# A change to a kernel

A Trainium2 kernel in Tile. Each change is traced through the code before it is run; then its result is given, and at the end why.

## The inputs

From the reference program:

~~~python
D_MODEL = 2048
BATCH = 1
SEQ = 256
DEPTH = 1
D_MIX = D_MODEL
HEAD_DIM = 64
NSA_HEADS = 16
NSA_KV_GROUPS = 2
NSA_REP = NSA_HEADS // NSA_KV_GROUPS
NSA_WIDTH = NSA_HEADS * HEAD_DIM
KV_WIDTH = NSA_KV_GROUPS * HEAD_DIM
CMP_BLOCK = 32
CMP_STRIDE = 16
CMP_HIDDEN = 256
SEL_BLOCK = 64
SEL_TOPK = 16
WINDOW = 512
Q_BLOCK = 128
FORCED_SCORE = 1.0e4
SSM_WIDTH = D_MIX - NSA_WIDTH
SSM_HEADDIM = 64
SSM_HEADS = SSM_WIDTH // SSM_HEADDIM
SSM_GROUPS = 4
SSM_REP = SSM_HEADS // SSM_GROUPS
SSM_STATE = 128
CONV_WIDTH = 4
CHUNK = 256
XBC_WIDTH = SSM_WIDTH + 2 * SSM_GROUPS * SSM_STATE
ROPE_THETA = 500000.0
ROT_DIM = HEAD_DIM // 4
N_EXPERT_GROUPS = 4
EXPERTS_PER_GROUP = 8
N_EXPERTS = N_EXPERT_GROUPS * EXPERTS_PER_GROUP
EXPERT_TOPK = 2
D_EXPERT = 512
MOE_BLOCK = 128
DEEPNORM_ALPHA = (2 * DEPTH) ** 0.25
DEEPNORM_BETA = (8 * DEPTH) ** -0.25
NORM_EPS = 1e-5
PROJ_WIDTHS = (NSA_WIDTH, 6 * KV_WIDTH, 3 * NSA_HEADS, SSM_WIDTH, XBC_WIDTH, SSM_HEADS)
~~~

The reference program's inputs, by name, type and shape:

~~~text
x: float32 [1, 256, 2048]
positions: int32 [1, 256]
w_in: float32 [1, 2048, 4928]
cmp_k_pe: float32 [1, 32, 64]
cmp_k_w1: float32 [1, 2048, 256]
cmp_k_b1: float32 [1, 256]
cmp_k_w2: float32 [1, 256, 64]
cmp_v_pe: float32 [1, 32, 64]
cmp_v_w1: float32 [1, 2048, 256]
cmp_v_b1: float32 [1, 256]
cmp_v_w2: float32 [1, 256, 64]
conv_w: float32 [1, 4, 1, 2048]
conv_b: float32 [1, 2048]
dt_bias: float32 [1, 16]
a_log: float32 [1, 16]
d_skip: float32 [1, 16]
ssm_norm_w: float32 [1, 1024]
w_out: float32 [1, 2048, 2048]
ln1_g: float32 [1, 2048]
ln1_b: float32 [1, 2048]
w_router_group: float32 [1, 2048, 4]
b_router_group: float32 [1, 4]
w_router_expert: float32 [1, 2048, 32]
b_router_expert: float32 [1, 32]
w_gate: float32 [1, 32, 2048, 512]
w_up: float32 [1, 32, 2048, 512]
w_down: float32 [1, 32, 512, 2048]
ln2_g: float32 [1, 2048]
ln2_b: float32 [1, 2048]
~~~

## The kernel

This version passes the check below. Parts that the changes do not touch are left out, as marked.

~~~python
import math
from contextlib import ExitStack
import numpy as np
import concourse.bass as bass
import concourse.tile as tile
from concourse import mybir
from concourse._compat import with_exitstack
F32 = mybir.dt.float32
F32R = mybir.dt.float32r
BF16 = mybir.dt.bfloat16
I32 = mybir.dt.int32
AF = mybir.ActivationFunctionType
OP = mybir.AluOpType
X = mybir.AxisListType.X
PSUM = bass.MemoryType.PSUM
P = 128
T = 256
D = 2048
KT = D // P
NEG = -1.0e30
ALPHA = 2.0 ** 0.25
EPS = 1e-5
TINY = float(np.finfo(np.float32).tiny)
INV_FREQ = (np.float32(500000.0) ** (-np.arange(0, 16, 2, dtype=np.float32) / np.float32(16))).astype(np.float32)
# ... lines 25 to 27 left out
MAGIC = 12582912.0
NE = 32
CAP = 64
FE = 512
NBLK = 7
RAW = (0, 1, 2, 3)
SPLIT = ((4, 5), (6, 7), (8, 9))
XT_HI, XT_LO = (10, 11), (12, 13)
QS = (14, 15)
KS = 16
YN_HI, YN_LO = 17, 18
XBC = (19, 20)
XTOK = (19, 20)
EARLY, CMP = 16, 19
CW1 = ((14, 15), (17, 18))
KHL, QHL = 20, (17, 20)
DXS, U2, ZS = 14, 15, 16
YS_HI, YS_LO = 10, 11
ACC = (12, 13)
HP = (17, 18)
RT = 19
XGS = 19
RING = (20, 14, 16, 15, 21, 22, 23, 0, 1, 2, 3, 8, 9, 4, 5, 6, 7, 10, 11) + ACC
WORK = 23
OVER = (4, 5, 6, 7)
def bcast_rows(ap, n=P):
    return bass.AP(tensor=ap.tensor, offset=ap.offset, ap=[[0, n]] + [list(d) for d in ap.ap])
@with_exitstack
def block_kernel(ctx: ExitStack, tc: tile.TileContext, I: dict, out: bass.AP):
    nc = tc.nc
    pe, dve, act, pool = nc.tensor, nc.vector, nc.scalar, nc.gpsimd
    consts = ctx.enter_context(tc.tile_pool(name="consts", bufs=1))
    big = ctx.enter_context(tc.tile_pool(name="big", bufs=1))
    ps = ctx.enter_context(tc.tile_pool(name="ps", bufs=1, space=PSUM))
    ctx.enter_context(tc.manual_schedule())
    BANKS = {"acc": 3, "s": 2, "t": 2, "o": 1}
    def bank(tag, name, dt=F32):
        return ps.tile([P, 512], dt, name=name, tag=tag, bufs=BANKS[tag])
    extra = {}
    def slot(i, name, dt=F32):
        if i > 20:
            return extra[0].tile([P, 2048], dt, name=name, tag=f"s{i}")
        return big.tile([P, 2048], dt, name=name, tag=f"s{i}")
    def f(ap):
        return ap.bitcast(F32)
    w_in, w_out = I["w_in"][0], I["w_out"][0]
    x_tok = [slot(XTOK[a], f"xtok{a}") for a in range(2)]
    def load_x(c):
        for a in range(2):
            nc.sync.dma_start(x_tok[a][:, c * 512:(c + 1) * 512], I["x"][0][a * P:(a + 1) * P, c * 512:(c + 1) * 512])
    early = slot(EARLY, "early")
    w_gd = early[:, :KT * 64].rearrange("p (k c) -> p k c", c=64)
    ident = consts.tile([P, P], F32, name="ident")
# ... lines 81 to 84 left out
    fr = fctx.enter_context(tc.tile_pool(name="front", bufs=1))
    wk = fctx.enter_context(tc.tile_pool(name="fwork", bufs=2))
# ... lines 87 to 90 left out
    pos_i = fr.tile([P, 2], I32, name="pos_i")
    nc.scalar.dma_start(pos_i, I["positions"][0].rearrange("(a p) -> p a", p=P))
    posc_i = fr.tile([16, 1], I32, name="posc_i")
# ... lines 94 to 96 left out
    dtb = fr.tile([P, 16], F32, name="dtb")
    nega = fr.tile([P, 16], F32, name="nega")
    dsk = fr.tile([P, 16], F32, name="dsk")
    cw2v = fr.tile([P, 2, 64], F32, name="cw2v")
    off, at = {}, 0
# ... lines 102 to 104 left out
    def load_gd(c):
        r = slice(512 * c, 512 * (c + 1))
        nc.sync.dma_start(w_gd[:, 4 * c:4 * c + 4, 0:48], w_in[r, 1792:1840].rearrange("(k p) c -> p k c", p=P))
        nc.sync.dma_start(w_gd[:, 4 * c:4 * c + 4, 48:64], w_in[r, 4912:4928].rearrange("(k p) c -> p k c", p=P))
    def load_small():
        for n, r in rows:
            a = I[n]
            nc.gpsimd.dma_start(prm[off[n]:off[n] + r, :], bass.AP(tensor=a.tensor, offset=a.offset, ap=[[P, r], [1, P]]))
        nc.gpsimd.dma_start(dtb, bcast_rows(I["dt_bias"][0]))
        nc.gpsimd.dma_start(nega, bcast_rows(I["a_log"][0]))
    def load_small2():
        for j, n in enumerate(("ln1_g", "ln1_b")):
            nc.sync.dma_start(prm2[16 * j:16 * j + 16, :], I[n][0].rearrange("(k p) -> k p", p=P))
            nc.sync.dma_start(ln1[:, j], I[n][0].rearrange("(p k) -> p k", p=P))
        nc.sync.dma_start(cw2v, I["cmp_v_w2"][0].rearrange("(k p) c -> p k c", p=P))
        nc.sync.dma_start(dsk, bcast_rows(I["d_skip"][0]))
    identb = fr.tile([P, P], BF16, name="identb")
    identr = fr.tile([P, P], F32R, name="identr")
    maskb = fr.tile([P, P], BF16, name="maskb")
    dve.memset(maskb, 0.0)
    pool.affine_select(maskb, maskb, pattern=[[-1, P]], compare_op=OP.is_ge, fill=NEG, base=0,
                       channel_multiplier=1)
    sel = early[:, 1568:1696].rearrange("p (j c) -> p j c", j=2)
# ... lines 128 to 131 left out
    tri = fr.tile([P, T], F32, name="tri")
    dve.memset(tri, 1.0)
    pool.affine_select(tri, tri, pattern=[[1, T]], compare_op=OP.is_ge, fill=0.0, base=0,
                       channel_multiplier=-1)
    cm01 = fr.tile([P, 2, 16], F32, name="cm01")
    dve.memset(cm01, 1.0)
    pool.affine_select(cm01, cm01, pattern=[[P, 2], [-16, 16]], compare_op=OP.is_ge, fill=0.0, base=-31,
                       channel_multiplier=1)
    blockm = fr.tile([P, 8], F32, name="blockm")
    dve.memset(blockm, 1.0)
    pool.affine_select(blockm, blockm, pattern=[[-16, 8]], compare_op=OP.is_ge, fill=0.0, base=0,
                       channel_multiplier=1)
    pool.affine_select(blockm, blockm, pattern=[[16, 8]], compare_op=OP.is_ge, fill=0.0, base=15,
                       channel_multiplier=-1)
    oh2 = early[:64, 1408:1440].rearrange("p (j c) -> p j c", j=2)
# ... lines 147 to 157 left out
    ones = consts.tile([P, P], F32, name="ones")
    dve.memset(ones, 1.0)
    onesb = consts.tile([P, P], BF16, name="onesb")
    dve.memset(onesb, 1.0)
    strictb = consts.tile([P, P], BF16, name="strictb")
    dve.memset(strictb, 1.0)
    pool.affine_select(strictb, strictb, pattern=[[1, P]], compare_op=OP.is_gt, fill=0.0, base=0,
                       channel_multiplier=-1)
    epsc = consts.tile([P, 1], F32, name="epsc")
    dve.memset(epsc, EPS)
    slots = consts.tile([P, P], F32, name="slots")
    pool.iota(slots, pattern=[[1, P]], base=1, channel_multiplier=0, allow_small_or_imprecise_dtypes=True)
    desc = consts.tile([P, NE], F32, name="desc")
    pool.iota(desc, pattern=[[-1, NE]], base=NE, channel_multiplier=0, allow_small_or_imprecise_dtypes=True)
    bi = consts.tile([P, 8], F32, name="bi")
    pool.iota(bi, pattern=[[1, 8]], base=0, channel_multiplier=0, allow_small_or_imprecise_dtypes=True)
    ln1 = consts.tile([P, 2, KT], F32, name="ln1")
    dve.tensor_copy(identb, ident)
    dve.tensor_copy(identr, ident)
    cmneg = fr.tile([P, 2, 16], F32, name="cmneg")
    dve.tensor_scalar(cmneg, cm01, -1.0, -NEG, op0=OP.add, op1=OP.mult)
    ohr = fr.tile([64, 16], F32R, name="ohr")
# ... lines 180 to 184 left out
    NP = len(pieces)
    raws, splits = {}, {}
    def load(i):
        if i >= NP:
            return
        n, c0, w, k4 = pieces[i]
        src = w_out if n[0] == "o" else w_in
        cols = 256 if n == "a" else 512
        t = slot(RAW[i % 4], f"raw{i}").rearrange("p (k c) -> p k c", k=4)[:, :, :cols]
        nc.sync.dma_start(t, src[k4 * 512:(k4 + 1) * 512, c0:c0 + cols].rearrange("(k p) c -> p k c", p=P))
        raws[i] = t
# ... lines 196 to 219 left out
    def x_t(c):
        for a in range(2):
            pt = bank("t", "p_xt")
            for k in range(4):
                pe.transpose(pt[:, k * P:(k + 1) * P], x_tok[a][:, (4 * c + k) * P:(4 * c + k + 1) * P], ident)
            ptv = pt.rearrange("p (k t) -> p k t", k=4)
            k0 = 4 * (c % 2)
            hi = xh[c // 2][:, k0:k0 + 4, a * P:(a + 1) * P]
            act.copy(hi, ptv)
            dve.tensor_tensor(xl[c // 2][:, k0:k0 + 4, a * P:(a + 1) * P], ptv, f(hi), op=OP.subtract)
    cw1 = []
    def load_cw1(j):
        kv, h = j // 2, j % 2
        src = I["cmp_k_w1" if kv == 0 else "cmp_v_w1"][0].rearrange("(k p) c -> p k c", p=P)
        if h == 0:
            cw1.append([slot(s, "cw1").rearrange("p (k c) -> p k c", c=256) for s in CW1[kv]])
        nc.sync.dma_start(cw1[kv][h], src[:, 8 * h:8 * h + 8])
    pcol = fr.tile([P, 156], F32, name="pcol")
    cs = fr.tile([P, 2, 2, 8], F32, name="cs")
    csc = fr.tile([16, 1, 2, 8], F32, name="csc")
    def params():
        p_prm = bank("t", "p_prm")
        pe.transpose(p_prm[:, :124], prm, ident[:124, :124])
        dve.tensor_copy(pcol[:, :124], p_prm[:, :124])
    def params2():
        p_prm = bank("t", "p_prm2")
        pe.transpose(p_prm[:, :32], prm2, ident[:32, :32])
        dve.tensor_copy(pcol[:, 124:156], p_prm[:, :32])
    def rope_table(tab, pos, n, cols, name):
        pf = fr.tile([n, cols, 1], F32, name=name + "_pf")
        dve.tensor_copy(pf[:, :, 0], pos)
        ang = fr.tile([n, cols, 2, 8], F32, name=name + "_ang")
        for j in range(8):
            dve.tensor_scalar(ang[:, :, :, j], pf.to_broadcast([n, cols, 2]), float(INV_FREQ[j]), None, op0=OP.mult)
        k = fr.tile([n, cols, 2, 8], F32, name=name + "_k")
# ... lines 255 to 265 left out
    def rope(dst, src, cos, sin, tmp):
        x1, x2 = src[..., 0:8], src[..., 8:16]
        dve.tensor_mul(tmp[..., 0:8], x2, sin)
        dve.tensor_mul(tmp[..., 8:16], x1, sin)
        dve.tensor_mul(dst[..., 0:8], x1, cos)
        dve.tensor_mul(dst[..., 8:16], x2, cos)
        dve.tensor_sub(dst[..., 0:8], dst[..., 0:8], tmp[..., 0:8])
        dve.tensor_add(dst[..., 8:16], dst[..., 8:16], tmp[..., 8:16])
    pacc = {}
    yh, yl = {}, {}
    def xk(tl, kt):
        return tl[kt // 8][:, kt % 8]
# ... lines 278 to 317 left out
    def half_done(i, n, last):
        split(i + 2, 1)
        if last:
            evac(n, 0, pacc[n][0])
        for fn, args in mid.get(i, []):
            fn(*args)
    cmp_ = {}
    gates = fr.tile([P, 2, 16, 3], F32, name="gates")
    dt = fr.tile([P, 2, 16], F32, name="dt")
    v_sb = fr.tile([P, 2, 2, P], F32, name="v_sb")
# ... lines 328 to 330 left out
    acc = {}
    stats = {}
    def conv(q4, b, p):
        cw0, cb0 = off["conv_w"], off["conv_b"]
        col = lambda r, ct: pcol[:, r + ct:r + ct + 1]
        cts = [4 * q4 + 2 * b + j for j in range(2)]
        src = [p[:, j * T:(j + 1) * T] for j in range(2)]
        dst = [xbc[q4 // 2][:, ct % 8] for ct in cts]
        for j in range(2):
            act.activation(dst[j], src[j], AF.Identity, scale=col(cw0 + 48, cts[j]), bias=col(cb0, cts[j]))
        for s in (1, 2, 3):
            for j in range(2):
                dve.scalar_tensor_tensor(dst[j][:, s:], src[j][:, :T - s], col(cw0 + 16 * (3 - s), cts[j]),
                                         dst[j][:, s:], op0=OP.mult, op1=OP.add)
    def evac_q(n, a, pq):
        p = pq.rearrange("p (h d) -> p h d", d=64)
        if a == 0:
            qhl[n] = slot(QHL[int(n[1])], "qhl", F32R).rearrange("p (a h u d) -> p a h u d", a=2, h=8, u=2)
        qr = wk.tile([P, 8, 64], F32, name="qr", tag="w2")
        act.activation(qr, p, AF.Copy, scale=0.125)
        tmp = wk.tile([P, 8, 16], F32, name="qrt")
        src = wk.tile([P, 8, 16], F32, name="qrs")
        dve.tensor_scalar(src, p[:, :, 0:16], 0.125, None, op0=OP.mult)
        rope(qr, src, cs[:, a, 0:1, :].to_broadcast([P, 8, 8]), cs[:, a, 1:2, :].to_broadcast([P, 8, 8]), tmp)
        qrs[n, a] = qr
    def split_q(n, a):
        qr, qh = qrs.pop((n, a)), qhl[n][:, a]
        act.copy(qh[:, :, 0], qr)
        dve.tensor_tensor(qh[:, :, 1], qr, f(qh[:, :, 0]), op=OP.subtract)
    def evac(n, a, pb):
# ... lines 361 to 368 left out
        elif n == "kv":
# ... lines 370 to 373 left out
            kr = wk.tile([P, 2, 2, 64], F32, name="kr", tag="w2")
            act.copy(kr, pk)
            dve.tensor_copy(v_sb[:, a], p[:, :, 1, :])
            tmp = wk.tile([P, 2, 2, 16], F32, name="krt", tag="qrt")
# ... lines 378 to 404 left out
    dta = fr.tile([P, 2, 16], F32, name="dta")
    nacs = fr.tile([P, 2, 16], F32, name="nacs")
    acr = fr.tile([64, T], F32R, name="acr")
    def gates_dt():
# ... lines 409 to 412 left out
        dneg = fr.tile([P, 2, 16], F32, name="dneg")
# ... lines 414 to 423 left out
    def decay_sums():
# ... lines 425 to 433 left out
        zero = wk.tile([64, T], F32, name="zero", tag="w1")
# ... lines 435 to 439 left out
    kcr = fr.tile([P, 2, 2, 16], F32R, name="kcr")
# ... lines 441 to 458 left out
    def cmp_hidden():
        ph = bank("t", "p_hid")[:, :256]
        for i in range(8):
            for kv in range(2):
                for j in range(2):
                    q = 32 * (2 * kv + j)
                    pe.matmul(ph[q:q + 32], kb[kv][:, 2 * i + j].rearrange("p g c -> p (g c)"),
                              cw1[kv][i // 4][:, (2 * i + j) % 8], start=(i == 0), stop=(i == 7),
                              skip_group_check=True)
        hs = wk.tile([P, 256], F32, name="hs", tag="w1")
        act.copy(hs, ph)
        cmp_[1] = hs
    def cmp_gelu():
# ... lines 472 to 476 left out
        for kv in range(2):
            b0 = off["cmp_k_b1" if kv == 0 else "cmp_v_b1"]
            ht = fr.tile([P, 2, 2, 16], F32, name=f"hidT{kv}")
# ... lines 480 to 484 left out
    def cmp_keys():
# ... lines 486 to 492 left out
        tmpc = fr.tile([16, 2, 16], F32, name="kct")
# ... lines 494 to 497 left out
    def cmp_keys_t():
        kc2 = cmp_[2]
        pkt = bank("t", "p_kct")[:, :32].rearrange("p (g c) -> p g c", g=2)
        for g in range(2):
            pe.transpose(pkt[:, g], kc2[:, g].rearrange("p u d -> p (u d)"), ident[:16, :16])
        dve.tensor_copy(kcr[:, :, 0], pkt)
        dve.tensor_tensor(kcr[:, :, 1], pkt, f(kcr[:, :, 0]), op=OP.subtract)
    vcb, pcT = {}, {}
    def cmp_values_rep(g):
        vcb["rep"] = wk.tile([P, 2, 8, 16], F32, name="rep", tag="w1")
        dve.tensor_copy(vcb["rep"], hidT[1][:, :, g, None, :].to_broadcast([P, 2, 8, 16]))
    def cmp_values(g):
        rep = vcb.pop("rep")
        vcb[g] = fr.tile([P, 8, 64], F32, name=f"vcb{g}")
        pvc = bank("t", "p_vc")[:, :64]
        for m in range(2):
            pe.matmul(pvc, rep[:, m].rearrange("p r c -> p (r c)"), cw2v[:, m], start=(m == 0), stop=(m == 1))
        dve.tensor_tensor(vcb[g], pvc[:, None, :].to_broadcast([P, 8, 64]),
                          blockm[:, :, None].to_broadcast([P, 8, 64]), op=OP.mult)
    ks_ = {}
    qs = {}
    def keys_t(a):
        if a == 0:
            ks_[0] = slot(KS, "kst", F32R).rearrange("p (h y g t) -> p h y g t", h=2, y=2, g=2)
        for h in range(2):
            pt = bank("t", "p_kt", F32R)
            for j in range(4):
                pe.transpose(pt[:, j * P:(j + 1) * P], khl[0][:, a, h, j].rearrange("p u d -> p (u d)"), identr)
            (act.copy if h else dve.tensor_copy)(
                ks_[0][:, h, :, :, a * P:(a + 1) * P], f(pt).rearrange("p (y g t) -> p y g t", y=2, g=2))
    def queries_t(half, a):
        if a == 0:
            qs[half] = slot(QS[half], f"qs{half}", F32R).rearrange("p (h t) -> p h t", t=T)
        for j in range(2):
            pt = bank("t", "p_qt", F32R)
            for h in range(4):
                pe.transpose(pt[:, h * P:(h + 1) * P], qhl[f"q{half}"][:, a, 4 * j + h].rearrange("p u d -> p (u d)"),
                             identr)
            (act.copy if j else dve.tensor_copy)(
                qs[half][:, 4 * j:4 * j + 4, a * P:(a + 1) * P], f(pt).rearrange("p (h t) -> p h t", h=4))
    def cmp_scores(g):
        for a in range(2):
            psc = bank("t", "p_sc")[:, :256].rearrange("p (h u c) -> p h u c", h=8, u=2)
            for h in range(8):
                pe.matmul(psc[:, h], qs[g][:, h, a * P:(a + 1) * P], kcr[:, g].rearrange("p u c -> p (u c)"),
                          start=True, stop=True)
            sc = wk.tile([P, 8, 16], F32, name="sc")
            dve.tensor_tensor(sc, psc[:, :, 0], cmneg[:, a, None, :].to_broadcast([P, 8, 16]), op=OP.add)
            dve.tensor_tensor(sc, sc, psc[:, :, 1], op=OP.add)
            scs[g, a] = sc
    def cmp_softmax(g, a):
        sc = scs[g, a]
        mx = wk.tile([P, 8], F32, name="scm")
# ... lines 551 to 554 left out
        sm = wk.tile([P, 8], F32, name="scs")
# ... lines 556 to 561 left out
    def cmp_probs_t(g):
        pt = bank("t", "p_pct")
        for a in range(2):
            pe.transpose(pt[:, a * P:(a + 1) * P], scs[g, a].rearrange("p h c -> p (h c)"), ident)
        pcT[g] = fr.tile([P, T], F32, name="pcT")
        act.copy(pcT[g], pt[:, :T])
    PR, PT = {}, {}
    def scores(h):
        g, hh = h // 8, h % 8
        pr = wk.tile([P, 2, 2, T], F32, name="pr")
        nm = wk.tile([P, 2, 2], F32, name="nm")
        sm = wk.tile([P, 2, 2], F32, name="sm")
# ... lines 574 to 591 left out
    def probs_t(h):
        pr = PR.pop(h)
        PT[h] = wk.tile([P, 2, 384], F32, name="pT")
        for y in range(2):
            pt = bank("t", "p_pt")[:, :384]
            pe.transpose(pt[:, 0:P], pr[:, 0, y, 0:P], ident)
            pe.transpose(pt[:, P:2 * P], pr[:, 1, y, 0:P], ident)
            pe.transpose(pt[:, 2 * P:3 * P], pr[:, 1, y, P:2 * P], ident)
            (act.copy if y else dve.tensor_copy)(PT[h][:, y], pt)
# ... lines 601 to 618 left out
    def xbc_silu(h):
        v = xbc[h].rearrange("p c t -> p (c t)")
        act.activation(v, v, AF.Silu)
    def xs_t(j, a):
        if j == 0 and a == 0:
            ssm["dxs"] = slot(DXS, "dxs").rearrange("p (a h d) -> p a h d", a=2, d=64)
        pt = bank("t", "p_xs")
        for i in range(4):
            pe.transpose(pt[:, i * P:(i + 1) * P], xbc[0][:, 4 * j + i, a * P:(a + 1) * P], ident)
        dve.tensor_tensor(ssm["dxs"][:, a, 8 * j:8 * j + 8], pt.rearrange("p (h d) -> p h d", d=64),
                          dt[:, a, 8 * j:8 * j + 8, None].to_broadcast([P, 8, 64]), op=OP.mult)
    def decays(i):
        g = i // 2
        if i % 2 == 0:
# ... lines 633 to 635 left out
            cbm = wk.tile([P, 384], F32, name="cbm", tag="pT")
# ... lines 637 to 643 left out
        dc = wk.tile([P, 2, 384], F32, name="dc", tag="pr")
# ... lines 645 to 656 left out
        py = bank("o", "p_y")[:, :T]
# ... lines 658 to 667 left out
    def z_silu(h):
        z = zs_[0][:, 4 * h:4 * h + 4].rearrange("p c t -> p (c t)")
        act.activation(z, z, AF.Silu)
    def gate_z(g):
        u = ssm["u2"][:, 2 * g:2 * g + 2]
        dve.tensor_mul(u, u, zs_[0][:, 2 * g:2 * g + 2])
    def norm_squares(g):
        u2 = ssm["u2"]
        if g == 0:
            yh["1"] = slot(YS_HI, "ys_hi", F32R).rearrange("p (c t) -> p c t", t=T)
            yl["1"] = slot(YS_LO, "ys_lo", F32R).rearrange("p (c t) -> p c t", t=T)
        ssm["sq", g] = wk.tile([P, 2, T], F32, name="sq", tag="w2")
        act.activation(ssm["sq", g], u2[:, 2 * g:2 * g + 2], AF.Square)
    def norm_var(g):
        sq = ssm.pop(("sq", g))
        pv = bank("t", "p_var")[:, :T]
        for n in range(2):
            pe.matmul(pv, ones, sq[:, n], start=(n == 0), stop=(n == 1))
        rs = wk.tile([P, T], F32, name="rs", tag="w1")
        act.activation(rs, pv, AF.Sqrt, scale=1.0 / 256.0, bias=epsc)
        ssm["rs", g] = rs
    def group_norm(g):
        u2 = ssm["u2"]
        rs = ssm.pop(("rs", g))
        dve.reciprocal(rs, rs)
        nw0 = off["ssm_norm_w"]
        for i in (2 * g, 2 * g + 1):
            dve.scalar_tensor_tensor(u2[:, i], u2[:, i], pcol[:, nw0 + i:nw0 + i + 1], rs, op0=OP.mult, op1=OP.mult)
    def norm_split(g):
        s = slice(2 * g, 2 * g + 2)
        act.copy(yh["1"][:, s], ssm["u2"][:, s])
        dve.tensor_tensor(yl["1"][:, s], ssm["u2"][:, s], f(yh["1"][:, s]), op=OP.subtract)
    def reload_x():
        for a in range(2):
            acc[a] = slot(ACC[a], f"acc{a}")
            nc.sync.dma_start(acc[a], I["x"][0][a * P:(a + 1) * P])
            stats[a] = consts.tile([P, 4, 6], F32, name=f"st{a}")
# ... lines 705 to 718 left out
    def router_weights():
        tmp = wk.tile([P, KT, 36], F32, name="rtt", tag="pr")
        dve.tensor_add(rt["sel"], ident[:, 0:36], ident[:, 64:100])
        pool.tensor_tensor(tmp, rt["w"], pcol[:, 140:156, None].to_broadcast([P, KT, 36]), op=OP.mult)
        dve.tensor_reduce(rt["bw"][:, 1], tmp.rearrange("p k c -> p c k"), axis=X, op=OP.add)
        pool.tensor_tensor(rt["w"], rt["w"], pcol[:, 124:140, None].to_broadcast([P, KT, 36]), op=OP.mult)
        dve.tensor_reduce(rt["bw"][:, 0], rt["w"].rearrange("p k c -> p c k"), axis=X, op=OP.add)
    def router_sums():
        pw = bank("t", "p_rw")[:, :72]
        pe.matmul(pw, ones, rt["bw"].rearrange("p v c -> p (v c)"), start=True, stop=True)
        dve.tensor_scalar(rt["cw"][:, 0], pw[:, :36], -1.0, None, op0=OP.mult)
        dve.tensor_tensor(rt["cw"][:, 1], pw[:, 36:], rt["b"], op=OP.add)
    def sums_t(c, a):
        pt = bank("t", "p_at")
        for k in range(4):
            pe.transpose(pt[:, k * P:(k + 1) * P], acc[a][:, c * 512 + k * P:c * 512 + (k + 1) * P], ident)
        act.copy(rt["at"][a], pt.rearrange("p (k t) -> p k t", k=4))
    def router(c, a):
        for k in range(4):
            pe.matmul(rt["lg"][:, a], rt["at"][a][:, k], rt["w"][:, 4 * c + k], start=False, stop=(k == 3),
                      skip_group_check=True)
    def router_t(c):
        if c == 0:
            rt["lt"] = bank("s", "p_lt")[:, :T]
        for k2, a, u in [(k2, a, u) for k2 in (0, 2) for a in range(2) for u in range(2)]:
            k = k2 + u
            pe.matmul(rt["lt"][64 * u:64 * u + 36, a * P:(a + 1) * P], rt["w"][:, 4 * c + k], rt["at"][a][:, k],
                      start=(c == 0 and k < 2 and a == 0), stop=(c == 2 and k > 1), skip_group_check=True)
    def router_back():
        lt = rt["lts"]
        dve.memset(lt, 0.0)
        for u in range(2):
            r = slice(64 * u, 64 * u + 36)
            (act.copy if u else dve.tensor_copy)(lt[r], rt["lt"][r])
    def router_sum():
        rt["lg"] = bank("s", "p_lg")[:, :72].rearrange("p (a c) -> p a c", a=2)
        for a in range(2):
            pe.matmul(rt["lg"][:, a], rt["lts"][:, a * P:(a + 1) * P], rt["sel"], start=(a == 0), stop=False,
                      skip_group_check=True)
    fill, mid = {}, {}
    def at_mid(i, fn, *args):
        mid.setdefault(i, []).append((fn, args))
    def at_piece(i, fn, *args):
        fill.setdefault(i, []).append((fn, args))
    at_mid(0, x_t, 2)
    at_mid(1, x_t, 3)
# ... lines 765 to 818 left out
    for g in range(4):
# ... lines 820 to 822 left out
        at_piece(43 + g, group_norm, g)
        at_mid(45 + g if g < 3 else 47, norm_split, g)
    at_piece(44, load_router)
    at_piece(46, router_weights)
    at_mid(48, router_sums)
    for c in range(3):
        for a in range(2):
            at_mid(50 + 2 * c, sums_t, c, a)
        at_piece(50 + 2 * c, router_t, c)
    at_piece(54, router_back)
    at_mid(55, router_sum)
    wgate, wup, wdown = I["w_gate"][0], I["w_up"][0], I["w_down"][0]
    LASTP = NE // 2 - 1
    DOWN = [(c, 512 * c, 512) for c in range(4)]
    DOWN_LAST = DOWN[:3] + [(3, 1536, 256), (3, 1792, 256)]
    items = []
    for pr in range(NE // 2):
        gu = [(nm, src, 2 * pr + u, q) for nm, src in (("g", wgate), ("u", wup)) for q in range(4) for u in range(2)]
        dn = [("d", wdown, 2 * pr + u, (lo, w)) for c, lo, w in (DOWN_LAST if pr == LASTP else DOWN) for u in range(2)]
        items += gu[:14] + dn[:5] + gu[14:] + dn[5:] if pr == 0 else gu + dn
    items += [("row", "ln2_g"), ("row", "ln2_b")]
    ring = {"next": 0, "tiles": {}, "free": list(RING)}
    def ring_load(n=1):
        for it in items[ring["next"]:ring["next"] + n]:
            at = ring["free"].pop(0)
            t = slot(at, "w" + it[0])
            if it[0] == "row":
                nc.sync.dma_start(t, bcast_rows(I[it[1]][0]))
                ring["tiles"][it] = t, at
                continue
            nm, src, e, q = it
            if nm == "d":
                lo, w = q
                t = t[:, :4 * w].rearrange("p (f d) -> p f d", f=4)
                nc.sync.dma_start(t, src[e].rearrange("(p f) d -> p f d", p=P)[:, :, lo:lo + w])
            else:
                nc.sync.dma_start(t, src[e].rearrange("(p q k) f -> p q (k f)", p=P, q=4)[:, q])
                t = t.rearrange("p (k f) -> p k f", f=FE)
            ring["tiles"][nm, e, q] = t, at
        ring["next"] += n
    def ring_take(*key):
        t, at = ring["tiles"].pop(key)
        if at not in ACC and at != WORK:
            ring["free"].append(at)
        return t
    def ring_fill():
        ring_load(len(ring["free"]))
    x_t(0)
    split(0)
# ... lines 872 to 874 left out
    for i in range(NP):
        split(i + 2, 0)
        mm(i)
        for fn, args in fill.get(i, []):
            fn(*args)
        if i == 44:
            ring_load(3)
        if i == 48:
            fctx.close()
            extra[0] = ctx.enter_context(tc.tile_pool(name="extra", bufs=1))
            mo = ctx.enter_context(tc.tile_pool(name="moe", bufs=1))
            mw = ctx.enter_context(tc.tile_pool(name="mwork", bufs=1))
            gb1 = mo.tile([8, 512], F32, name="gb1")
            for j, n in enumerate(("ln1_g", "ln1_b")):
                nc.sync.dma_start(gb1[4 * j:4 * j + 4], I[n][0].rearrange("(c d) -> c d", c=4))
            ring_load(4)
    ring_load(len(RING) - 9)
    hpm = {a: slot(HP[a], f"hp{a}").rearrange("p (k q) -> p k q", q=P) for a in range(2)}
    def norm_stats(a, st):
        mv = mo.tile([P, 2], F32, name=f"mv{a}")
        dve.bn_aggr(mv, st)
        rstd = mo.tile([P, 1], F32, name=f"rstd{a}")
        act.activation(rstd, mv[:, 1:2], AF.Sqrt, bias=epsc)
        dve.reciprocal(rstd, rstd)
        return mv, rstd
    lg = mo.tile([P, 2, 36], F32, name="lg")
# ... lines 901 to 903 left out
    alid = mo.tile([8, 8], F32, name="alid")
# ... lines 905 to 907 left out
    hv = [hpm[a].rearrange("p k q -> p q k") for a in range(2)]
    av = [acc[a].rearrange("p (q k) -> p q k", k=KT) for a in range(2)]
    for a in range(2):
        mv, rstd = ms[a]
        nmr = mo.tile([P, 1], F32, name=f"nmr{a}")
        dve.scalar_tensor_tensor(nmr, mv[:, 0:1], -1.0, rstd, op0=OP.mult, op1=OP.mult)
        ms[a] += (nmr,)
    for a in range(2):
        dve.scalar_tensor_tensor(lg[:, a], rt["cw"][:, 0], ms[a][0][:, 0:1], rt["lg"][:, a], op0=OP.mult, op1=OP.add)
    for a in range(2):
        dve.scalar_tensor_tensor(lg[:, a], lg[:, a], ms[a][1], rt["cw"][:, 1], op0=OP.mult, op1=OP.add)
    for c in range(4):
        for a in range(2):
            mv, rstd, nmr = ms[a]
            act.activation(hv[a][:, :, 4 * c:4 * c + 4], av[a][:, :, 4 * c:4 * c + 4], AF.Identity, scale=rstd, bias=nmr)
    RES = {}
    def res_rows(j, tag="acc"):
        RES[j] = bank(tag, "p_row")
        pe.matmul(RES[j], alid[:, j:j + 1].to_broadcast([8, P]), gb1, start=True, stop=True)
    res_rows(0)
    def residual(j):
        p = RES.pop(j)
        c = j % 4
        for a in range(2):
            s = slice(512 * c, 512 * c + 512)
            if j == 0:
                acc[a] = slot(ACC[a], f"sum{a}")
            if j < 4:
                dve.tensor_tensor(acc[a][:, s].rearrange("p (q k) -> p q k", k=KT),
                                  hpm[a].rearrange("p k q -> p q k")[:, 32 * c:32 * c + 32],
                                  p.rearrange("p (q k) -> p q k", k=KT), op=OP.mult)
            else:
                dve.tensor_tensor(acc[a][:, s], acc[a][:, s], p, op=OP.add)
    def small_t(name, shape, dt_=F32):
        return mo.tile([P] + list(shape), dt_, name=name)
    mg = small_t("mg", [2])
    dve.reduce_max(mg, lg[:, :, 0:4], axis=X)
    key4 = small_t("key4", [2, 4])
    for a in range(2):
        dve.scalar_tensor_tensor(key4[:, a], lg[:, a, 0:4], mg[:, a:a + 1], desc[:, :4], op0=OP.is_equal, op1=OP.mult)
    kg = small_t("kg", [2])
    dve.reduce_max(kg, key4, axis=X)
    dve.tensor_tensor(key4, key4, kg[:, :, None].to_broadcast([P, 2, 4]), op=OP.not_equal)
    el = small_t("el", [2, NE])
    for a in range(2):
        dve.scalar_tensor_tensor(el[:, a].rearrange("p (g e) -> p g e", g=4), key4[:, a, :, None].to_broadcast([P, 4, 8]),
                                 NEG, lg[:, a, 4:36].rearrange("p (g e) -> p g e", g=4), op0=OP.mult, op1=OP.add)
    dve.tensor_scalar(alid[:, 1:], ident[:8, 1:8], ALPHA, None, op0=OP.mult)
    res_rows(1)
    top = small_t("top", [2, 8])
    key = small_t("key", [2, NE])
    above = small_t("above", [2, NE])
    topk = small_t("topk", [2, 8])
    Mb = small_t("Mb", [2, NE], BF16)
    for a in range(2):
        dve.max(top[:, a], el[:, a])
    for a in range(2):
        dve.scalar_tensor_tensor(key[:, a], el[:, a], top[:, a, 1:2], desc, op0=OP.is_ge, op1=OP.mult)
        dve.tensor_scalar(above[:, a], el[:, a], top[:, a, 1:2], 64.0, op0=OP.is_gt, op1=OP.mult)
    dve.tensor_add(key, key, above)
    for a in range(2):
        dve.max(topk[:, a], key[:, a])
    for a in range(2):
        dve.tensor_scalar(Mb[:, a], key[:, a], topk[:, a, 1:2], None, op0=OP.is_ge)
    prk = bank("s", "p_rk")[:, :96].rearrange("p (a e) -> p a e", a=3)
    pe.matmul(prk[:, 0], strictb, Mb[:, 0], start=True, stop=True)
    pe.matmul(prk[:, 1], onesb, Mb[:, 0], start=True, stop=False)
    pe.matmul(prk[:, 1], strictb, Mb[:, 1], start=False, stop=True)
    pe.matmul(prk[:, 2], onesb, Mb[:, 0], start=True, stop=False)
    pe.matmul(prk[:, 2], onesb, Mb[:, 1], start=False, stop=True)
    R = small_t("R", [2, NE])
    dve.scalar_tensor_tensor(R, prk[:, 0:2], 1.0, Mb, op0=OP.add, op1=OP.mult)
    SEL, SW = {}, {}
    def one_hots(pr):
        S = mw.tile([P, 2, P], F32, name="S", bufs=2)
        dve.tensor_tensor(S.rearrange("p a (u s) -> p a u s", u=2), slots[:, None, None, :CAP].to_broadcast([P, 2, 2, CAP]),
                          R[:, :, 2 * pr:2 * pr + 2, None].to_broadcast([P, 2, 2, CAP]), op=OP.is_equal)
        SEL[pr] = S
    def gather(dst, S, c):
        pg = bank("t", "p_g")
        for k in range(4):
            for a in range(2):
                pe.matmul(pg[:, k * P:(k + 1) * P], hpm[a][:, 4 * c + k], S[:, a], start=(a == 0), stop=(a == 1))
        for k in range(4):
            kk = 4 * c + k
            if c % 2:
                act.activation(dst[:, kk], pg[:, k * P:(k + 1) * P], AF.Identity, scale=ln1[:, 0, kk:kk + 1],
                               bias=ln1[:, 1, kk:kk + 1])
            else:
                dve.tensor_scalar(dst[:, kk], pg[:, k * P:(k + 1) * P], ln1[:, 0, kk:kk + 1],
                                  ln1[:, 1, kk:kk + 1], op0=OP.mult, op1=OP.add)
    def weights_t(pr):
        S = SEL.pop(pr)
        for a in range(2):
            for u in range(2):
                s = slice(64 * u, 64 * u + 64)
                dve.tensor_scalar(S[:, a, s], S[:, a, s], wt[:, a, 2 * pr + u:2 * pr + u + 1], None, op0=OP.mult)
        pt = bank("o", "p_sw")[:, :T]
        for a in range(2):
            pe.transpose(pt[:, a * P:(a + 1) * P], S[:, a], ident)
        swT = mw.tile([P, T], F32, name="swT")
        act.copy(swT, pt)
        SW[pr] = swT
    def combine(swT, ys, lo, w, fin=None):
        s = slice(lo, lo + w)
        for a in range(2):
            pc = bank("acc", "p_co")[:, :w]
            pe.matmul(pc, swT[:, a * P:(a + 1) * P], ys, start=True, stop=True)
            dve.tensor_add(acc[a][:, s], acc[a][:, s], pc)
            if fin:
                for h in range(lo, lo + w, 256):
                    dve.bn_stats(fin[a][:, h // 256], acc[a][:, h:h + 256])
    def hidden(pg, pu):
        am, aT = WK[0][:, 0:512], WK[0][:, 512:1024].rearrange("p (q s) -> p q s", q=4)
        act.activation(am, pg, AF.Silu)
        dve.tensor_mul(am, am, pu)
        yield
        pt = bank("o", "p_ht")
        for q in range(4):
            pe.transpose(pt[:, q * P:(q + 1) * P], am[:, q::4], ident)
        act.copy(aT, pt.rearrange("p (q s) -> p q s", q=4))
        yield aT
    WK = {}
    wt = small_t("wt", [2, NE])
    cnt = small_t("cnt", [NE])
    def weights():
        eg = small_t("eg", [2, 4])
        dve.tensor_tensor(eg, lg[:, :, 0:4], mg[:, :, None].to_broadcast([P, 2, 4]), op=OP.subtract)
        act.activation(eg, eg, AF.Exp)
        r2 = small_t("r2", [2])
        dve.tensor_sub(r2, top[:, :, 1], top[:, :, 0])
        act.activation(r2, r2, AF.Exp)
        gg = small_t("gg", [2])
        dve.reduce_sum(gg, eg, axis=X)
        wa = small_t("wa", [2])
        dve.tensor_scalar(wa, r2, 1.0, None, op0=OP.add)
        dve.tensor_mul(wa, wa, gg)
        dve.reciprocal(wa, wa)
        wb = small_t("wb", [2])
        dve.tensor_mul(wb, wa, r2)
        dve.tensor_sub(wa, wa, wb)
        for a in range(2):
            dve.tensor_scalar(wt[:, a], el[:, a], top[:, a, 0:1], wa[:, a:a + 1], op0=OP.is_equal, op1=OP.mult)
            dve.scalar_tensor_tensor(wt[:, a], wt[:, a], wb[:, a:a + 1], Mb[:, a], op0=OP.add, op1=OP.mult)
    tabi = small_t("tabi", [9], I32)
    ind = small_t("ind", [8, NE])
    base = small_t("base", [8])
    def block_table():
        nb = small_t("nb", [NE])
        nb2 = small_t("nb2", [NE])
        dve.tensor_scalar(nb, cnt, float(CAP) + 0.5, None, op0=OP.is_gt)
        dve.tensor_scalar(nb2, cnt, float(CAP + P) + 0.5, None, op0=OP.is_gt)
        dve.tensor_add(nb, nb, nb2)
        dve.memset(nb2, 0.0)
        end = small_t("end", [NE])
        dve.tensor_tensor_scan(end, nb, nb2, 0.0, op0=OP.add, op1=OP.add)
        beg = small_t("beg", [NE])
        dve.tensor_sub(beg, end, nb)
        tmp = small_t("indt", [8, NE])
        bib = bi[:, :, None].to_broadcast([P, 8, NE])
        dve.tensor_tensor(ind, beg[:, None, :].to_broadcast([P, 8, NE]), bib, op=OP.is_le)
        dve.tensor_tensor(tmp, end[:, None, :].to_broadcast([P, 8, NE]), bib, op=OP.is_gt)
        dve.tensor_mul(ind, ind, tmp)
        tab = small_t("tab", [9])
        dve.tensor_tensor(tmp, ind, desc[:, None, :].to_broadcast([P, 8, NE]), op=OP.mult)
        dve.reduce_max(tab[:, 0:8], tmp, axis=X)
        dve.tensor_scalar(tab[:, 0:8], tab[:, 0:8], -1.0, float(NE), op0=OP.mult, op1=OP.add)
        dve.tensor_scalar(tab[:, 0:8], tab[:, 0:8], float(NE - 1), None, op0=OP.min)
        dve.tensor_copy(tab[:, 8:9], end[:, NE - 1:NE])
        dve.tensor_copy(tabi, tab)
        dve.tensor_tensor(tmp, ind, beg[:, None, :].to_broadcast([P, 8, NE]), op=OP.mult)
        dve.reduce_sum(base, tmp, axis=X)
        dve.tensor_sub(base, bi, base)
        dve.tensor_scalar(base, base, float(P), float(CAP), op0=OP.mult, op1=OP.add)
    st2 = {a: mo.tile([P, 8, 6], F32, name=f"st2{a}") for a in range(2)}
    one_hots(0)
    dve.tensor_copy(cnt, prk[:, 2])
    xg = slot(XGS, "xg").rearrange("p (k s) -> p k s", s=P)
    gather(xg, SEL[0], 0)
    gather(xg, SEL[0], 1)
    ring_fill()
    besides = {(0, "g", 0): [(gather, xg, SEL[0], 2)], (0, "g", 1): [(gather, xg, SEL[0], 3)],
               (0, "u", 0): [(weights,)],
               (1, "g", 0): [(res_rows, 4), (res_rows, 5)],
               (1, "g", 1): [(residual, 4), (residual, 5), (res_rows, 6), (res_rows, 7)],
               (1, "g", 2): [(residual, 6), (residual, 7)],
               (1, "u", 0): [(block_table,)]}
    for pr in range(NE // 2):
        pg, pu = bank("s", "p_gate"), bank("s", "p_up")
        for nm, pp in (("g", pg), ("u", pu)):
            for q in range(4):
                tl = [ring_take(nm, 2 * pr + u, q) for u in range(2)]
                for k in range(4):
                    kk = 4 * q + k
                    for u in range(2):
                        pe.matmul(pp[64 * u:64 * u + 64, :], xg[:, kk, 64 * u:64 * u + 64], tl[u][:, k],
                                  start=(kk == 0), stop=(kk == KT - 1), skip_group_check=True)
                ring_fill()
                for fn, *args in besides.get((pr, nm, q), []):
                    fn(*args)
        if pr < LASTP:
            one_hots(pr + 1)
        if pr == 0:
            WK[0] = slot(WORK, "work")
        hid = hidden(pg, pu)
        next(hid)
        if pr < LASTP:
            xg = slot(XGS, "xg").rearrange("p (k s) -> p k s", s=P)
            gather(xg, SEL[pr + 1], 0)
            gather(xg, SEL[pr + 1], 1)
        if pr == 0:
            residual(0)
            residual(1)
        aT = next(hid)
        weights_t(pr)
        late = None
        for i, (c, lo, w) in enumerate(DOWN_LAST if pr == LASTP else DOWN):
            tl = [ring_take("d", 2 * pr + u, (lo, w)) for u in range(2)]
            py = bank("acc", "p_dn")[:, :w]
            for q in range(4):
                for u in range(2):
                    pe.matmul(py[64 * u:64 * u + 64, :], aT[:, q, 64 * u:64 * u + 64], tl[u][:, q], start=(q == 0),
                              stop=(q == 3), skip_group_check=True)
            ring_fill()
            ys = WK[0][:, 1024 + 512 * (i % 2):1024 + 512 * (i % 2) + w]
            act.copy(ys, py)
            if pr < LASTP and c < 2:
                gather(xg, SEL[pr + 1], c + 2)
            if pr == 0 and c in (0, 1):
                res_rows(c + 2)
                residual(c + 2)
            if late:
                combine(*late)
            late = (SW[pr], ys, lo, w, st2 if pr == LASTP else None)
        combine(*late)
        SW.pop(pr)
    nblk = nc.values_load(tabi[0:1, 8:9], min_val=0, max_val=NBLK)
    ov = mw
    with tc.For_i(0, nblk, 1) as b:
        e = nc.values_load(tabi[0:1, bass.ds(b, 1)], engines=[mybir.EngineType.SP], min_val=0, max_val=NE - 1)
        indb = ov.tile([P, NE], F32, name="indb")
        dve.tensor_copy(indb, ind[:, bass.ds(b, 1), :].rearrange("p o e -> p (o e)"))
        baseb = ov.tile([P, 1], F32, name="baseb")
        dve.tensor_copy(baseb, base[:, bass.ds(b, 1)])
        S = ov.tile([P, 2, P], F32, name="oS", tag="S", bufs=2)
        rs = ov.tile([P, 2, 2], F32, name="ors")
        for a in range(2):
            t1 = ov.tile([P, NE], F32, name="ot1")
# ... lines 1156 to 1160 left out
            dve.tensor_scalar(S[:, a], slots, rs[:, a, 0:1], None, op0=OP.is_equal)
        xg = slot(XGS, "oxg").rearrange("p (k s) -> p k s", s=P)
        for c in range(4):
            gather(xg, S, c)
        for a in range(2):
            dve.tensor_scalar(S[:, a], S[:, a], rs[:, a, 1:2], None, op0=OP.mult)
# ... lines 1167 to 1169 left out
        swT = ov.tile([P, T], F32, name="oswT", tag="swT")
# ... lines 1171 to 1173 left out
        for src, pp in ((wgate, pg), (wup, pu)):
            for q in range(4):
                t = slot(OVER[n % 4], "w_o")
                n += 1
                nc.sync.dma_start(t, src[bass.ds(e, 1)].rearrange("o (p q k) f -> p (o q) (k f)", p=P, q=4)[:, q])
                t = t.rearrange("p (k f) -> p k f", f=FE)
                for k in range(4):
                    kk = 4 * q + k
                    pe.matmul(pp, xg[:, kk], t[:, k], start=(kk == 0), stop=(kk == KT - 1))
        hid = hidden(pg, pu)
        next(hid)
        aT = next(hid)
        for c in range(4):
            t = slot(OVER[n % 4], "w_o").rearrange("p (f d) -> p f d", f=4)
            n += 1
            nc.sync.dma_start(t, wdown[bass.ds(e, 1)].rearrange("o (p f) d -> p (o f) d", p=P)[:, :, c * 512:(c + 1) * 512])
            py = bank("acc", "p_dn")
            for q in range(4):
                pe.matmul(py, aT[:, q], t[:, q], start=(q == 0), stop=(q == 3))
            ys = WK[0][:, 1024 + 512 * (c % 2):1536 + 512 * (c % 2)]
            act.copy(ys, py)
            combine(swT, ys, 512 * c, 512, st2)
    gb = [ring["tiles"].pop(("row", n))[0] for n in ("ln2_g", "ln2_b")]
    mv = small_t("mv2", [2, 2])
    for a in range(2):
        dve.bn_aggr(mv[:, a], st2[a])
    rstd = small_t("rstd2", [2])
    act.activation(rstd, mv[:, :, 1], AF.Sqrt, bias=epsc)
    dve.reciprocal(rstd, rstd)
    nmr = small_t("nmr2", [2])
    dve.scalar_tensor_tensor(nmr, mv[:, :, 0], -1.0, rstd, op0=OP.mult, op1=OP.mult)
    units = [(a, slice(c * 512, (c + 1) * 512)) for a in range(2) for c in range(4)]
    for i, (a, s) in enumerate(units):
        if i % 2 == 0:
            continue
        act.activation(acc[a][:, s], acc[a][:, s], AF.Identity, scale=rstd[:, a:a + 1], bias=nmr[:, a:a + 1])
    for i in (0, 1, 3, 2, 5, 4, 7, 6):
        a, s = units[i]
        v = acc[a][:, s]
        if i % 2 == 0:
            dve.scalar_tensor_tensor(v, v, mv[:, a, 0:1], gb[0][:, s], op0=OP.subtract, op1=OP.mult)
            dve.scalar_tensor_tensor(v, v, rstd[:, a:a + 1], gb[1][:, s], op0=OP.mult, op1=OP.add)
        else:
            dve.tensor_mul(v, v, gb[0][:, s])
            pool.tensor_tensor(v, v, gb[1][:, s], op=OP.add)
        nc.sync.dma_start(out[0][a * P:(a + 1) * P, s], v)
_INS = ['x', 'positions', 'w_in', 'cmp_k_pe', 'cmp_k_w1', 'cmp_k_b1', 'cmp_k_w2', 'cmp_v_pe', 'cmp_v_w1',
        'cmp_v_b1', 'cmp_v_w2', 'conv_w', 'conv_b', 'dt_bias', 'a_log', 'd_skip', 'ssm_norm_w', 'w_out', 'ln1_g',
        'ln1_b', 'w_router_group', 'b_router_group', 'w_router_expert', 'b_router_expert', 'w_gate', 'w_up',
        'w_down', 'ln2_g', 'ln2_b']
def kernel(**inputs):
    import concourse.bacc as bacc
    from concourse.bass_utils import run_bass_kernel_spmd
    nc = bacc.Bacc("TRN2", target_bir_lowering=False, num_devices=1)
    arrays, aps = {}, {}
    for name in _INS:
        a = np.ascontiguousarray(inputs[name])
        arrays["in_" + name] = a
        aps[name] = nc.dram_tensor("in_" + name, a.shape, mybir.dt.from_np(a.dtype), kind="ExternalInput").ap()
    out = nc.dram_tensor("out", (1, T, D), F32, kind="ExternalOutput").ap()
# ... lines 1234 to 1238 left out
~~~

## The check

Each version is built for the chip and then run in the instruction-level simulator with its race detector on. The run must end, and the outputs must be finite and agree with the reference within bounds. A version can fail by a data race, a semaphore race, a deadlock, NaN or inf, wrong values, a read of memory that it has not written, or a refusal by the build. The simulator fills memory that was never written with NaN and refuses most reads of bytes that still belong to an earlier tile. Tile gives a tile its slot at its first write; tiles of one tag take their slots in the order in which the code first writes them, while other ready work may be reordered; a deadlock over slots is found when the kernel is built.

## Change 1, to the kernel above

~~~diff
--- before.py
+++ after.py
@@ -834,7 +834,7 @@
     wgate, wup, wdown = I["w_gate"][0], I["w_up"][0], I["w_down"][0]
     LASTP = NE // 2 - 1
     DOWN = [(c, 512 * c, 512) for c in range(4)]
-    DOWN_LAST = DOWN[:3] + [(3, 1536, 256), (3, 1792, 256)]
+    DOWN_LAST = [(c // 2, 256 * c, 256) for c in range(8)]
     items = []
     for pr in range(NE // 2):
         gu = [(nm, src, 2 * pr + u, q) for nm, src in (("g", wgate), ("u", wup)) for q in range(4) for u in range(2)]
@@ -887,6 +887,8 @@
             gb1 = mo.tile([8, 512], F32, name="gb1")
             for j, n in enumerate(("ln1_g", "ln1_b")):
                 nc.sync.dma_start(gb1[4 * j:4 * j + 4], I[n][0].rearrange("(c d) -> c d", c=4))
+            descf = mo.tile([P, NE], F32, name="descf")
+            dve.tensor_scalar(descf, desc, 1.0 / 64.0, None, op0=OP.mult)
             ring_load(4)
     ring_load(len(RING) - 9)
     hpm = {a: slot(HP[a], f"hp{a}").rearrange("p (k q) -> p k q", q=P) for a in range(2)}
@@ -956,15 +958,14 @@
     res_rows(1)
     top = small_t("top", [2, 8])
     key = small_t("key", [2, NE])
-    above = small_t("above", [2, NE])
     topk = small_t("topk", [2, 8])
     Mb = small_t("Mb", [2, NE], BF16)
     for a in range(2):
         dve.max(top[:, a], el[:, a])
     for a in range(2):
-        dve.scalar_tensor_tensor(key[:, a], el[:, a], top[:, a, 1:2], desc, op0=OP.is_ge, op1=OP.mult)
-        dve.tensor_scalar(above[:, a], el[:, a], top[:, a, 1:2], 64.0, op0=OP.is_gt, op1=OP.mult)
-    dve.tensor_add(key, key, above)
+        dve.scalar_tensor_tensor(key[:, a], el[:, a], top[:, a, 1:2], descf, op0=OP.is_ge, op1=OP.mult)
+    for a in range(2):
+        dve.scalar_tensor_tensor(key[:, a], el[:, a], top[:, a, 1:2], key[:, a], op0=OP.is_gt, op1=OP.add)
     for a in range(2):
         dve.max(topk[:, a], key[:, a])
     for a in range(2):
@@ -1084,14 +1085,13 @@
     dve.tensor_copy(cnt, prk[:, 2])
     xg = slot(XGS, "xg").rearrange("p (k s) -> p k s", s=P)
     gather(xg, SEL[0], 0)
-    gather(xg, SEL[0], 1)
     ring_fill()
-    besides = {(0, "g", 0): [(gather, xg, SEL[0], 2)], (0, "g", 1): [(gather, xg, SEL[0], 3)],
+    besides = {(0, "g", 0): [(gather, xg, SEL[0], 1), (gather, xg, SEL[0], 2)], (0, "g", 1): [(gather, xg, SEL[0], 3)],
                (0, "u", 0): [(weights,)],
                (1, "g", 0): [(res_rows, 4), (res_rows, 5)],
                (1, "g", 1): [(residual, 4), (residual, 5), (res_rows, 6), (res_rows, 7)],
                (1, "g", 2): [(residual, 6), (residual, 7)],
-               (1, "u", 0): [(block_table,)]}
+               (1, "u", 0): [(block_table,)], (LASTP, "u", 0): [(weights_t, LASTP)]}
     for pr in range(NE // 2):
         pg, pu = bank("s", "p_gate"), bank("s", "p_up")
         for nm, pp in (("g", pg), ("u", pu)):
@@ -1119,7 +1119,8 @@
             residual(0)
             residual(1)
         aT = next(hid)
-        weights_t(pr)
+        if pr < LASTP:
+            weights_t(pr)
         late = None
         for i, (c, lo, w) in enumerate(DOWN_LAST if pr == LASTP else DOWN):
             tl = [ring_take("d", 2 * pr + u, (lo, w)) for u in range(2)]
@@ -1207,16 +1208,25 @@
         if i % 2 == 0:
             continue
         act.activation(acc[a][:, s], acc[a][:, s], AF.Identity, scale=rstd[:, a:a + 1], bias=nmr[:, a:a + 1])
-    for i in (0, 1, 3, 2, 5, 4, 7, 6):
+    def scaled(i):
         a, s = units[i]
         v = acc[a][:, s]
         if i % 2 == 0:
             dve.scalar_tensor_tensor(v, v, mv[:, a, 0:1], gb[0][:, s], op0=OP.subtract, op1=OP.mult)
+        else:
+            dve.tensor_mul(v, v, gb[0][:, s])
+    def shifted(i):
+        a, s = units[i]
+        v = acc[a][:, s]
+        if i % 2 == 0:
             dve.scalar_tensor_tensor(v, v, rstd[:, a:a + 1], gb[1][:, s], op0=OP.mult, op1=OP.add)
         else:
-            dve.tensor_mul(v, v, gb[0][:, s])
             pool.tensor_tensor(v, v, gb[1][:, s], op=OP.add)
         nc.sync.dma_start(out[0][a * P:(a + 1) * P, s], v)
+    for fn, i in ((scaled, 0), (scaled, 1), (shifted, 1), (shifted, 0), (scaled, 3), (shifted, 3), (scaled, 2), (scaled, 5),
+                  (shifted, 2), (shifted, 5), (scaled, 4), (scaled, 7), (shifted, 4), (shifted, 7), (scaled, 6),
+                  (shifted, 6)):
+        fn(i)
 _INS = ['x', 'positions', 'w_in', 'cmp_k_pe', 'cmp_k_w1', 'cmp_k_b1', 'cmp_k_w2', 'cmp_v_pe', 'cmp_v_w1',
         'cmp_v_b1', 'cmp_v_w2', 'conv_w', 'conv_b', 'dt_bias', 'a_log', 'd_skip', 'ssm_norm_w', 'w_out', 'ln1_g',
         'ln1_b', 'w_router_group', 'b_router_group', 'w_router_expert', 'b_router_expert', 'w_gate', 'w_up',
~~~

### Trace

1. The diff, in order.
 - `DOWN_LAST` becomes eight 256-column pieces. It changes the keys and number of entries in `items`, hence the ring slots.
 - `descf` is a new [P, 32] tile in `mo`, written by VectorE inside `if i == 48`.
 - `above` is dropped. `key` comes from two `scalar_tensor_tensor` passes, the second in place.
 - `gather(xg, SEL[0], 1)` moves into `besides[(0,"g",0)]`.
 - `weights_t(LASTP)` moves to `besides[(LASTP,"u",0)]`, and the loop's call is guarded. It touches bank "o", `S` and `swT`.
 - The closing loop becomes `scaled`/`shifted` over `acc`.

2. `DOWN_LAST` keys and shapes. For c = 0..7 the tuples are (0,0,256), (0,256,256), ..., (3,1792,256). The loader stores `ring["tiles"][nm, e, q]` with q = (lo, w), and the reader takes `ring_take("d", 2 * pr + u, (lo, w))`, so the keys agree. The tile is cut to `4 * w` = 1024 of 2048 columns, and `py` to 256 of 512. `bn_stats` index `h // 256` runs 0..7 once each. Shapes hold.

3. Ring slots. Does a longer item list move anything that must stay put? `RING` = 20,14,16,15,21,22,23,0,1,2,3,8,9,4,5,6,7,10,11,12,13, that is 21 entries. `ring_load(3)`, `ring_load(4)`, `ring_load(12)` and then `ring_fill()` take items 0..20 into those in order. `ring_take` returns a slot unless `at in ACC` (12, 13) or `at == WORK` (23), so 18 slots circulate.

4. First trips. Pair 0 is laid out as `gu[:14] + dn[:5] + gu[14:] + dn[5:]`. Items 0..13 are consumed first; slot 23 (item 6) is not returned. Freed so far: 20,14,16,15,21,22,0,1,2,3,8,9,4. Items 19 and 20 (the last "u" quarter, slots 12 and 13) are consumed next and not returned. Then items 14..18 free 5,6,7,10,11. The cycle is C = [20,14,16,15,21,22,0,1,2,3,8,9,4,5,6,7,10,11]. From item 21 on, consumption follows item order (q then u, c then u), so item n takes C[(n − 21) mod 18]. The time of each fill does not alter this, as the list is first in, first out.

5. A middle trip: pair 1 starts at item 24, slot C[3] = 15, and its items are taken in the order listed, so the rotation stays intact.

6. Last trip, before the change. Fifteen pairs of 24 make 360 items; the last pair has 16 + 10 = 26. The rows are items 386 and 387. 365 mod 18 = 5 gives slot 22; 366 mod 18 = 6 gives slot 0. Neither is in `OVER = (4, 5, 6, 7)`.

7. Last trip, after the change. The last pair has 16 + 16 = 32 items, so the rows are items 392 and 393. 371 mod 18 = 11 gives C[11] = 9 for `ln2_g`. 372 mod 18 = 12 gives C[12] = 4 for `ln2_b`. Slot 4 belongs to `OVER`.

8. Who uses slot 4 after that? The row branch of `ring_load` issues `nc.sync.dma_start(t, bcast_rows(...))` into tile tag `s4` of `big`, a pool with `bufs=1`. It is loaded once item 375's slot is freed, during the last pair, so its first write precedes the loop. Its readers are `gb[1][:, s]` in `shifted`, after `tc.For_i`. In the loop, `t = slot(OVER[n % 4], "w_o")` asks for tag `s4` again and writes it with `nc.sync.dma_start`. The start of `n` is in left-out lines, but eight "g"/"u" trips and four down trips visit all four residues whatever it is. So the loop contains a tile of tag `s4` written while `ln2_b` is live.

9. Could the row be released earlier? `ring["tiles"].pop(("row", n))` is Python bookkeeping after the loop; the tile's accessors include the reads after it. Tile's release depends on all accessors, so slot 4 becomes free only after `shifted` has read it. Those reads follow `combine(swT, ys, 512 * c, 512, st2)` inside the loop, whose `acc` and `st2` they need. The `w_o` tile waits on the row's release; the row's readers wait on the loop. That is a closed cycle. One tag with one buffer has no second slot. Since `nblk` is a runtime value, the body is built in any case, so the cycle stands even when no block overflows.

10. `key` arithmetic. `descf` = (32 − e)/64, at most 0.5 and exact; `is_gt` adds 1. Values are 1 + descf above the second score, descf on ties, 0 below. That ranks as 64 + desc did. The in-place operand is elementwise with identical patterns. `desc` is written by `iota` long before, and `descf` exists before `key`. The space is 128 B per partition against the 256 B that `above` gave back. Sound.

11. `gather(..., 1)` in `besides[(0,"g",0)]`: that call runs after the q = 0 matmuls (kk 0..3, filled by gather 0) and before q = 1 (kk 4..7). Piece 2 comes with it and piece 3 after q = 1, each before its use. Closed.

12. `weights_t(LASTP)` early: `SEL[15]` is made in pair 14, whose four gathers all come before pair 15. `wt` is written in pair 0. `swT` of pair 14 has its last reader in `combine(*late)` at the end of pair 14. `SW[15]` is set before the down loop reads it. Bank "o" is emptied by `act.copy(swT, pt)` before `p_ht`. Closed.

13. Epilogue order: scaled 0,1,3,2,5,4,7,6; shifted 1,0,3,2,5,4,7,6. Each unit is scaled before it is shifted and stored, once each. The GpSimd add has only SBUF operands, as the Trainium skill's PSUM page requires.

14. Weighing. Every place but the ring closes. The six extra items rotate the `ln2_b` row into slot 4, which the overflow loop claims while that row is still to be read. This depends on no timing, and it is met at the build, when slots are assigned. The forecast is a deadlock over slots.

Verdict before the run: it deadlocks (chance of passing: 4 in 100).

### Result

The version deadlocked.

~~~text
DeadlockException: Deadlock detected!
Tile w_o_8608 (needed by I-8504, BassTileLoopBlock from kernel.py::1147) is waiting for a slot of tag 's4' of pool 'big' (bufs=1); all of that tag's slots are held by wrow_8336.
If the tiles on a line above must be live at the same time, raise bufs= for their tag or give some of them another tag.
  line 1244, in kernel: with tile.TileContext(nc) as tc:
~~~

## Trying a fix

Steps 7 to 9 found this fault: `wrow_8336` is the `ln2_b` row, item 393, in the only buffer of tag `s4`; `w_o_8608` asks for it inside the loop of line 1147. A repair can keep the loop's four tags clear of both rows' slots, 9 and 4.

~~~diff
--- before.py
+++ after.py
@@ -50,5 +50,5 @@
 RING = (20, 14, 16, 15, 21, 22, 23, 0, 1, 2, 3, 8, 9, 4, 5, 6, 7, 10, 11) + ACC
 WORK = 23
-OVER = (4, 5, 6, 7)
+OVER = (5, 6, 7, 10)
 def bcast_rows(ap, n=P):
     return bass.AP(tensor=ap.tensor, offset=ap.offset, ap=[[0, n]] + [list(d) for d in ap.ap])
~~~

By the trace's rotation, slots 5, 6, 7 and 10 last carry items 376 to 379, the first four down tiles of the last pair, all taken before the loop. The rows stay in 9 and 4, and `acc`, `hpm`, `xg` and `WK` use 12, 13, 17, 18, 19 and 23. Tag `s10` already exists at full size, so no space is added. The remaining risk is a left-out use of `OVER` or slot 10, or a second fault behind the deadlock; neither seems likely. Chance of passing: 93 in 100.

The patched version passed the check.

The run confirms that with `OVER = (5, 6, 7, 10)` the build finds slots for every tile and the outputs agree; the patched version was not run on a chip. The patch cures the fault and keeps all of change 1, though no run tested its other hunks alone. It adds no ordering of its own. The list is still fixed by hand, so another item count needs a recount of `OVER`.

## Why change 1 failed

The deciding rule is Tile's: a slot is freed only after all accessors of its tile, the reads behind the loop included. A tag with one buffer therefore cannot serve a tile inside the loop while a tile read after it still holds that buffer.

Before the change, the loop lines were protected by the item count alone: the rows fell in slots 22 and 0, outside `OVER = (4, 5, 6, 7)`. Nothing in the code ties that list to the length of `items`.

On a chip. The build stops while the instructions are being ordered, so no program exists and nothing reaches a chip.

The trace in hindsight. Step 7 decided it, with 372 mod 18 = 12 giving slot 4; steps 8 and 9 turned that into the cycle. These three hold. A recount agrees: 21 entries in `RING`, 19 loaded before `ring_fill` adds 2, three not returned, 18 circulating, and 360 + 32 = 392 items before the rows.

Step 8 noted that the start of `n` is left out; its point holds, as 12 consecutive values cover every residue. The patched version keeps the rest of change 1, so its pass agrees with steps 10 to 13, which found the key, gather, weight and epilogue edits sound.

To carry over. When a change alters how many items pass through a rotating slot list, recount which slot each tile that outlives the rotation ends in, and compare it with every fixed slot list used while that tile is still to be read.
